# A change to a kernel

A Trainium2 kernel in raw Bass. Each change is traced through the code before it is run; then its result is given, and at the end why.

## The inputs

From the reference program:

~~~python
D_MODEL = 1024
BATCH = 1
SEQ = 256
DEPTH = 1
ATT_HEADS = 8
ATT_KV_HEADS = 2
ATT_HEAD_DIM = 64
ATT_GROUP = ATT_HEADS // ATT_KV_HEADS
WINDOW = 128
BLOCK = 128
ML_HEADS = 4
ML_HEAD_DIM = 128
ML_CHUNK = 64
CONV_WIDTH = 4
MEM_LEN = 256
X_HEADS = 4
X_HEAD_DIM = 128
N_GROUPS = 4
EXPERTS_PER_GROUP = 8
N_EXPERTS = N_GROUPS * EXPERTS_PER_GROUP
TOP_K = 2
D_EXPERT = 512
MOE_BLOCK = 128
EPS = 1e-6
ATT_Q = ATT_HEADS * ATT_HEAD_DIM
ATT_KV = ATT_KV_HEADS * ATT_HEAD_DIM
ML_W = ML_HEADS * ML_HEAD_DIM
MIX_WIDTH = ATT_Q + ML_W
IN_SPLITS = [ATT_Q, ATT_KV, ATT_KV, 2 * ML_W, ML_W, ML_W, 2 * ML_HEADS]
IN_COLS = sum(IN_SPLITS)
IN_OFFSETS = [int(v) for v in np.cumsum(IN_SPLITS)[:-1]]
DEPTH_2 = 2
N_MIXERS = 4
D_FF = 2816
REL_BUCKETS = 32
REL_MAX_DIST = 2048
REL_HEADS = 8
A_HEADS = 8
A_HEAD_DIM = D_MODEL // A_HEADS
IDX_HEADS = 8
IDX_DIM = 64
TOPK_MAX = 256
Q_BLOCK = 128
A_IN = 3 * D_MODEL + IDX_HEADS * IDX_DIM + IDX_DIM + IDX_HEADS
B_CHUNK = 128
B_GROUPS = 8
def setup_inputs(seed=0):
    out = dict(first_inputs(seed))
    for name, value in second_inputs(seed + 1).items():
        if name != "x":
            out[name + "_2"] = value
    return out
def setup_inputs(seed=0):
    import zlib
    import numpy as np
    out = dict(_drawn_inputs(seed))
    spreads = {}
    factors = {'norm_cross': 8.0,
     'norm_mem': 4.162,
     'b_router_group': 16.131,
     'b_router_expert': 4.452,
     'b_b_in_2': 4.06,
     'b_ln_g_2': 3.416,
     'b_ln_b_2': 8.0,
     'norm_ffn': 3.106,
     'b_b_sp_2': 3.334}
    for name, (base, spread) in spreads.items():
        noise = np.random.default_rng([zlib.crc32(name.encode()), seed]).standard_normal(out[name].shape)
        drawn = base * np.exp(spread * noise) if base else spread * noise
        out[name] = __import__('jax').numpy.asarray(drawn.astype(out[name].dtype))
    for name, factor in factors.items():
        out[name] = (out[name] * factor).astype(out[name].dtype)
    return out
~~~

## The kernel

This version passes the check below. Parts that the changes do not touch are left out, as marked.

~~~python
import itertools
import numpy as np
import concourse.bass as bass
from concourse import mybir
from contextlib import ExitStack
F32 = mybir.dt.float32
F32R = mybir.dt.float32r
I32 = mybir.dt.int32
ALU = mybir.AluOpType
ACT = mybir.ActivationFunctionType
AX = mybir.AxisListType
NEG = -1.0e30
# ... lines 13 to 27 left out
T = range(2)
# ... lines 29 to 61 left out
    def up(self, name):
        assert name not in self.now, name
        self.n += self.step
        self.now[name] = self.n
        return self.sem, self.step
    def at(self, name):
        assert not self.known or name in self.known, name
        return self.sem, self.known.get(name, self.step)
# ... lines 70 to 147 left out
    parts, at = weight_parts()
# ... lines 149 to 156 left out
    buffer, left, after, extra = {}, {}, {}, {}
# ... lines 158 to 164 left out
        after[j] = None
# ... lines 166 to 180 left out
    at, oldest = {}, list(OPEN)
# ... lines 182 to 186 left out
    return at, sorted(RINGS, key=lambda p: (oldest.index(RINGS[p]), p))
# ... lines 188 to 192 left out
class Kernel:
    def __init__(self, nc, ctx, a, out, counts):
# ... lines 195 to 203 left out
        self.w_hi, self.w_lo, self.w_used = make("w_hi"), make("w_lo"), make("w_used")
        self.d = {n: make("d_" + n, 16) for n in LANDINGS}
        self.parts, self.at = weight_parts()
# ... lines 207 to 222 left out
        self.buffer, self.left, self.after, self.extra = split_plan(split, self.at["a_out"])
        for x in range(SPLIT):
            self.left[f0 + x] = max(i for i in self.expert if place[i] in SPLITS)
        at = self.place
# ... lines 227 to 233 left out
        self.XT = (at("XTh", 15912, 8, 256, dtype=F32R), at("XTl", 17960, 8, 256, dtype=F32R))
        self.wh = at("wh", 20008, SPLIT, PART, dtype=F32R)
        self.wl = at("wl", 26152, SPLIT, PART, dtype=F32R)
        self.PS = ctx.enter_context(nc.psum_tensor("PS", [128, 4096], F32))
# ... lines 238 to 242 left out
        self.late, self.places, self.before, self.slot = late, late[:, 0:256], late[:, 256:288], late[:, 288:296]
# ... lines 244 to 299 left out
        self.rt, self.both = here("rt", 6080, 2, 36), here("both", 5248, 2, 32, dtype=F32R)
# ... lines 301 to 325 left out
        self.hs = here("hs", 0, 4, 256)
# ... lines 327 to 363 left out
    def bank(self, b, n=512, o=0):
# ... lines 365 to 394 left out
        both = (self.wh[:, b, :], self.wl[:, b, :]) if b < SPLIT else self.more_a
# ... lines 396 to 414 left out
def fill_places(sp, k, some):
    for place, h in some:
        i = k.at["moe"] + OPEN.index(place)
        for ready in opened(k, place, h):
            sp.wait_ge(*ready)
# ... lines 420 to 424 left out
def load_part(sp, k, i):
# ... lines 426 to 430 left out
        both = k.a["wt"][k.part_at[i]:k.part_at[i + 2]].rearrange("(p n) -> p n", p=128)
# ... lines 432 to 435 left out
    if i in k.expert:
        if j == k.at["gate", 0][0]:
            for q in T:
                o = slice(1024 * q, 1024 * q + 1024)
# ... lines 440 to 463 left out
def split_hi(s, k, i):
# ... lines 465 to 469 left out
    s.activation(k.pieces(i)[0], k.raw(i), ACT.Copy).then_inc(*k.w_hi.up(i))
def split_lo(v, k, i):
    if i is None:
        return
    v.wait_ge(*k.w_hi.at(i))
    h, l = k.pieces(i)
    v.tensor_tensor(l, k.raw(i), h.bitcast(F32), ALU.subtract).then_inc(*k.w_lo.up(i))
HALVES = (slice(0, 1024), slice(1024, 2048))
def split_half_hi(s, k, i):
    s.wait_ge(*k.landing(i).at(i))
    s.activation(k.pieces(i)[0][:, HALVES[1]], k.raw(i)[:, HALVES[1]], ACT.Copy).then_inc(*k.w_hi.up(i))
def split_half_lo(v, k, i):
    h, l = [y[:, HALVES[1]] for y in k.pieces(i)]
    v.wait_ge(*k.w_hi.at(i))
    v.tensor_tensor(l, k.raw(i)[:, HALVES[1]], h.bitcast(F32), ALU.subtract).then_inc(*k.w_lo.up(i))
def quarter(x):
    return slice(512 * x, 512 * x + 512)
def quarter_name(i, x):
    return i if x == 3 else f"quarter{i}.{x}"
def split_quarter_hi(s, k, i, x):
    s.wait_ge(*(k.landing(i).at(i) if x > 1 else k.d[f"half{i}"].at(i)))
    s.activation(k.pieces(i)[0][:, quarter(x)], k.raw(i)[:, quarter(x)], ACT.Copy).then_inc(
        *k.w_hi.up(quarter_name(i, x)))
def split_quarter_lo(v, k, i, x):
    h, l = [y[:, quarter(x)] for y in k.pieces(i)]
    v.wait_ge(*k.w_hi.at(quarter_name(i, x)))
    v.tensor_tensor(l, k.raw(i)[:, quarter(x)], h.bitcast(F32), ALU.subtract).then_inc(
# ... lines 497 to 524 left out
def enter_gain(v, k, m, t, nn, ready, landed=None, gain=None, xg=None, x=None):
    if (t, nn) == (0, 0):
        v.wait_ge(*(k.d["gain"].at(m.name) if landed is None else landed))
    v.wait_ge(*ready)
# ... lines 529 to 531 left out
def enter_high(s, k, m, t, h, xt=None, halves=T):
    for nn in halves:
        s.wait_ge(*m.pe.at(f"xt{t}.{nn}"))
        s.activation((k.XT if xt is None else xt)[0][:, 4 * nn:4 * nn + 4, 128 * t:128 * t + 128],
                     k.bank(entry_bank(h, t, nn)).rearrange("p (k i) -> p k i", k=4), ACT.Copy).then_inc(
            *m.s.up(f"xh{t}.{nn}"))
def enter_scalar(s, k, m, t, h, ready, xg=None):
    enter_high(s, k, m, t, h)
    enter_squares(s, k, m, t, ready, xg)
# ... lines 541 to 548 left out
def plain_copy(s, k, t, nn):
    s.wait_ge(*k.moe.pe.at(f"xt{t}.{nn}"))
    s.activation(k.xcol[nn][:, :, 128 * t:128 * t + 128],
                 k.bank(nn).rearrange("p (k i) -> p k i", k=4), ACT.Copy).then_inc(*k.moe.s.up(f"xc{t}.{nn}"))
# ... lines 553 to 555 left out
def half_squares(s, k, nn):
    o = slice(512 * nn, 512 * nn + 512)
# ... lines 558 to 560 left out
def residual_in(s, k, t, nn):
    s.wait_ge(*k.cross.v.at(f"xx{t}.{nn}"))
    s.activation(k.bank(4 + 2 * t + nn), k.X[:, t, 512 * nn:512 * nn + 512], ACT.Copy).then_inc(
        *k.moe.s.up(f"xp{t}.{nn}"))
def enter_squares(s, k, m, t, ready, xg=None):
    s.wait_ge(*ready)
    s.activation((k.xg_ if xg is None else xg)[:, t, :], k.X[:, t, :], ACT.Square,
                 accum_out=k.ss[:, t:t + 1]).then_inc(*m.s.up(f"sq{t}"))
def enter_low(v, k, m, t, h, xt=None, halves=T):
    for nn in halves:
        hi, lo = [x[:, 4 * nn:4 * nn + 4, 128 * t:128 * t + 128] for x in (k.XT if xt is None else xt)]
        v.wait_ge(*m.s.at(f"xh{t}.{nn}"))
        v.tensor_tensor(lo, k.bank(entry_bank(h, t, nn)).rearrange("p (k i) -> p k i", k=4), hi.bitcast(F32),
                        ALU.subtract).then_inc(*m.v.up(f"xl{t}.{nn}"))
# ... lines 575 to 661 left out
def rows_part(pe, k, i, xt, p, nparts, jobs, more=None):
    pe.wait_ge(*k.w_lo.at(i))
    w = k.weights(i)
    for b, t, c0, c1 in jobs:
        for j in range(4):
            kk = 4 * p + j
            edge = kk == 0, kk == 4 * nparts - 1
            if t is None:
                mm = cols_of(pe, k, b, xt, kk, w, j, c0, c1, *edge)
            else:
                mm = rows_of(pe, k.bank(b, c1 - c0), xt, kk, t, w, j, c0, c1, *edge)
    if more is None:
        mm.then_inc(*k.w_used.up(i))
    elif more:
        mm.then_inc(*more)
# ... lines 677 to 698 left out
        pe.matmul(k.bank(b, 128), lhsT=left, rhs=right, start=True, stop=True)
def first_tensor(pe, k):
    m, PS, bank, XT, MT, M = k.first, k.PS, k.bank, k.XT, k.MT, k.memory
# ... lines 702 to 745 left out
    rows_part(pe, k, i + 2, XT, 0, 2, C_JOBS)
    enter_tensor(pe, k, M, 0, MEM_BANKS, k.memg)
    rows_part(pe, k, i + 3, XT, 1, 2, C_JOBS)
# ... lines 749 to 773 left out
    def values(t):
        for h in range(8):
            kv = 64 * (h // 4)
            for j in range(t + 1):
                mm = pe.matmul(bank(6, 64, 64 * h), lhsT=k.pT[:, (t + 1) * h + j, :], rhs=k.va[:, j, kv:kv + 64],
                               start=j == 0, stop=j == t)
        mm.then_inc(*m.pe.up(f"av{t}"))
# ... lines 781 to 798 left out
    values(0)
# ... lines 800 to 807 left out
    values(1)
# ... lines 809 to 826 left out
    rows_part(pe, k, i + 10, XT, 0, 2, rows[0:1], ())
# ... lines 828 to 830 left out
    rows_part(pe, k, i + 10, XT, 0, 2, rows[1:2])
    decay(1)
    forget(0)
    rows_part(pe, k, i + 11, XT, 1, 2, rows[0:1], m.pe.up("og0"))
# ... lines 835 to 837 left out
    rows_part(pe, k, i + 11, XT, 1, 2, rows[1:2])
    pe.wait_ge(*m.s.at("th0"))
    rows_part(pe, k, i + 12, MT, 0, 2, rows[0:1], ())
    pe.wait_ge(*m.s.at("th1"))
    rows_part(pe, k, i + 12, MT, 0, 2, rows[1:2])
# ... lines 843 to 851 left out
    rows_part(pe, k, i + 13, MT, 1, 2, rows)
# ... lines 853 to 972 left out
    pe.wait_ge(*c.v.at("ol0"))
# ... lines 974 to 996 left out
def first_vector(v, k):
    m, PS, bank, XT, M, c = k.first, k.PS, k.bank, k.XT, k.memory, k.cross
# ... lines 999 to 1066 left out
    v.tensor_tensor(lf3, lf3, ga3, ALU.subtract).then_inc(*m.v.up("lf"))
# ... lines 1068 to 1177 left out
    for t in T:
        h, l = [x[:, 0:4, 128 * t:128 * t + 128] for x in XT]
        v.wait_ge(*m.s.at(f"ah{t}"))
        v.tensor_tensor(l, bank(2 + t).rearrange("p (k i) -> p k i", k=4), h.bitcast(F32), ALU.subtract).then_inc(
# ... lines 1182 to 1200 left out
    for t in T:
        h, l = [x[:, 4:8, 128 * t:128 * t + 128] for x in XT]
        v.wait_ge(*m.s.at(f"hh{t}"))
        v.tensor_tensor(l, bank(2 + t).rearrange("p (k i) -> p k i", k=4), h.bitcast(F32), ALU.subtract).then_inc(
# ... lines 1205 to 1239 left out
    def low(t):
        h, l = [x[:, 0:4, 128 * t:128 * t + 128] for x in XT]
        v.wait_ge(*c.s.at(f"oh{t}"))
        v.tensor_tensor(l, bank(t).rearrange("p (h s) -> p h s", h=4), h.bitcast(F32), ALU.subtract).then_inc(
            *c.v.up(f"ol{t}"))
# ... lines 1245 to 1254 left out
    low(0)
# ... lines 1256 to 1261 left out
    low(1)
# ... lines 1263 to 1269 left out
def first_scalar(s, k):
    m, PS, bank, a, XT, M, c = k.first, k.PS, k.bank, k.a, k.XT, k.memory, k.cross
# ... lines 1272 to 1289 left out
    s.activation(k.frow, PS[0:8, 3072:3584], ACT.Copy).then_inc(*m.s.up("frow"))
    split_hi(s, k, k.after[i + 1])
    for t in T:
        s.wait_ge(*m.g.at(f"rs{t}"))
        s.wait_ge(*k.w_used.at(i + 1))
        s.activation(k.vm[:, t, :], bank(4 + t), ACT.Copy, scale=k.rstd[:, t:t + 1]).then_inc(*m.s.up(f"vm{t}"))
# ... lines 1296 to 1318 left out
    def turned(t, b, n0):
        s.wait_ge(*m.pe.at(f"pt{t}.{n0}"))
        s.activation(k.pT[:, n0:n0 + 8, :].rearrange("p a b -> p (a b)"), PS[:, 512 * b:512 * b + 1024],
                     ACT.Copy).then_inc(*m.s.up(f"pT{t}.{n0}"))
# ... lines 1323 to 1332 left out
    s.activation(k.crow, PS[0:4, 3584:3840], ACT.Copy).then_inc(*m.s.up("crow"))
# ... lines 1334 to 1353 left out
    for n in range(3):
        s.wait_ge(*m.pe.at(f"st{n}"))
        s.activation(k.pT[:, 4 * n:4 * n + 4, :].rearrange("p a b -> p (a b)"), bank(TURNED[n]), ACT.Copy).then_inc(
            *m.s.up(f"sT{n}"))
    s.wait_ge(*M.g.at("rs1"))
    for t in T:
        s.activation(k.vc[:, t, :], bank(2 + t), ACT.Copy, scale=k.rstdm[:, t:t + 1]).then_inc(*m.s.up(f"vc{t}"))
    split_hi(s, k, k.after[i + 13])
    split_hi(s, k, k.after[i + 14])
    for t in T:
        s.wait_ge(*m.pe.at(f"at{t}"))
        s.activation(XT[0][:, 0:4, 128 * t:128 * t + 128], bank(2 + t).rearrange("p (k i) -> p k i", k=4),
                     ACT.Copy).then_inc(*m.s.up(f"ah{t}"))
# ... lines 1367 to 1375 left out
    for t in T:
        s.wait_ge(*m.pe.at(f"ht{t}"))
        s.activation(XT[0][:, 4:8, 128 * t:128 * t + 128], bank(2 + t).rearrange("p (k i) -> p k i", k=4),
                     ACT.Copy).then_inc(*m.s.up(f"hh{t}"))
# ... lines 1380 to 1386 left out
    def row(t):
        s.wait_ge(*(k.w_used.at(i + 1) if t else c.pe.at("q0")))
        s.activation(k.qrow[:, t, :], bank(t), ACT.Copy).then_inc(*c.s.up(f"q{t}"))
# ... lines 1390 to 1392 left out
    s.activation(k.upper_r, k.upper, ACT.Copy).then_inc(*k.moe.s.up("upper"))
    row(1)
    s.wait_ge(*c.pe.at("qt1"))
    s.activation(k.qcT[:, :, 128:256], bank(5).rearrange("p (h s) -> p h s", h=4), ACT.Copy).then_inc(*c.s.up("qt1"))
# ... lines 1397 to 1403 left out
    def high(t):
        s.wait_ge(*c.pe.at(f"o{t}"))
        s.activation(XT[0][:, 0:4, 128 * t:128 * t + 128], bank(t).rearrange("p (h s) -> p h s", h=4),
                     ACT.Copy).then_inc(*c.s.up(f"oh{t}"))
    exp_pair(0, 0)
    exp_pair(0, 1)
    for x in T:
        s.wait_ge(*c.pe.at(("ph0", "pt0")[x]))
        s.activation(k.pcT[:, 0, 4 * x:4 * x + 4].rearrange("p a b -> p (a b)"), bank(2 + x), ACT.Copy).then_inc(
            *c.s.up(f"pT0.{x}"))
    exp_pair(1, 0)
    high(0)
    exp_pair(1, 1)
    s.wait_ge(*c.pe.at("pt1"))
    s.activation(k.pcT[:, 1].rearrange("p a b -> p (a b)"), PS[:, 3072:4096], ACT.Copy).then_inc(*c.s.up("pT1"))
    high(1)
# ... lines 1420 to 1485 left out
    m, bank = k.moe, k.bank
# ... lines 1487 to 1563 left out
def chunk_product(pe, k, i, n, b, left, first, final):
    for x in T:
        o = slice(64 * x, 64 * x + 64)
# ... lines 1567 to 1589 left out
    m, bank = k.moe, k.bank
# ... lines 1591 to 1694 left out
def moe_vector(v, k):
    m, bank = k.moe, k.bank
# ... lines 1697 to 1721 left out
        v.tensor_scalar(k.both[:, t], hit[:, t], NEVER, None, ALU.is_gt).then_inc(*m.v.up("both" + p))
# ... lines 1723 to 1728 left out
    def parted(t):
# ... lines 1730 to 1735 left out
        v.tensor_tensor(o12[:, 1, t], k.both[:, t].bitcast(F32), o12[:, 0, t], ALU.subtract).then_inc(*m.v.up(f"o2.{t}"))
# ... lines 1737 to 1760 left out
    v.tensor_tensor(k.gx, k.rt[:, :, 0:4], groups[:, :, 0:1].broadcast_to([128, 2, 4]), ALU.subtract).then_inc(
        *m.v.up("gx"))
    v.tensor_tensor(st[:, 2:4], best[:, :, 1], best[:, :, 0], ALU.subtract).then_inc(*m.v.up("ed"))
# ... lines 1764 to 1783 left out
def slots_ranks(v, k, m, ready, ranks, out, p=""):
    v.wait_ge(*ready)
# ... lines 1786 to 1793 left out
def seats_first(s, k, j):
    s.wait_ge(*k.moe.pe.at(f"xt{j}.0g"))
    for x in range(4):
        one = s.activation(k.xgT[j % 2][:, x, :], k.bank(2, 128, 128 * x), ACT.Copy, scale=k.col("ffn", x))
    one.then_inc(*k.moe.s.up(f"xc{j}.0g"))
def seats_zero(s, k):
    s.wait_ge(*k.moe.pe.at("xt0.1g"))
    for x in range(4):
        one = s.activation(k.xgT[0][:, 4 + x, :], k.bank(3, 128, 128 * x), ACT.Copy, scale=k.col("ffn", 4 + x))
# ... lines 1803 to 1818 left out
def experts_vector(v, k):
    m, bank = k.moe, k.bank
# ... lines 1821 to 1826 left out
    def low(j, nn):
        o = slice(512 * nn, 512 * nn + 512)
        v.wait_ge(*m.s.at(f"yh{j}.{nn}"))
        v.scalar_tensor_tensor(k.y[1][:, o], bank(2 + nn), k.gseat[:, j:j + 1], k.y[0][:, o].bitcast(F32), ALU.mult,
                               ALU.subtract).then_inc(*m.v.up(f"yl{j}.{nn}"))
# ... lines 1832 to 1837 left out
    for j in PAIRS:
        places(j)
        if j:
            low(j - 1, 0)
# ... lines 1842 to 1847 left out
            low(j - 1, 1)
# ... lines 1849 to 1858 left out
    def entered(t, nn):
        o = slice(512 * nn, 512 * nn + 512)
# ... lines 1861 to 1863 left out
    def split_low(x):
        h, l = [y[:, HALVES[x]] for y in k.pieces(a)]
        v.wait_ge(*k.w_hi.at(a if x else "f0"))
        v.tensor_tensor(l, k.raw(a)[:, HALVES[x]], h.bitcast(F32), ALU.subtract).then_inc(*k.w_lo.up(a if x else "f0"))
    split_low(0)
    low(15, 0)
# ... lines 1870 to 1873 left out
    low(15, 1)
# ... lines 1875 to 1898 left out
    m, PS = k.moe, k.PS
# ... lines 1900 to 1913 left out
def experts_scalar(s, k):
    m, bank = k.moe, k.bank
    s.wait_ge(*m.v.at("gseat"))
    def high(j, nn):
        s.wait_ge(*k.w_used.at(k.at["down", j][nn]))
        if j:
            s.wait_ge(*m.pe.at(f"c{j - 1}"))
        s.activation(k.y[0][:, 512 * nn:512 * nn + 512], bank(2 + nn), ACT.Copy,
                     scale=k.gseat[:, j:j + 1]).then_inc(*m.s.up(f"yh{j}.{nn}"))
    def turned(j):
# ... lines 1924 to 1926 left out
        s.activation(k.hT_.rearrange("p k i -> p (k i)"), bank(1), ACT.Copy).then_inc(*m.s.up(f"hc{j}"))
    for j in PAIRS:
        if j:
            turned(j - 1)
        if j == 15:
            s.wait_ge(*k.w_used.at(max(i for i in k.expert if k.lands[i] == "uc")))
            for nn in T:
                s.wait_ge(*m.pe.at(f"fin{4 * nn}"))
                s.activation(k.gfin[:, 512 * nn:512 * nn + 512], bank(2 + nn), ACT.Copy).then_inc(*m.s.up(f"fin{4 * nn}"))
# ... lines 1936 to 1938 left out
        s.activation(k.sg, bank(0), ACT.Silu, scale=k.rseat[:, j:j + 1]).then_inc(*m.s.up(f"si{j}"))
        if j:
            high(j - 1, 0)
            high(j - 1, 1)
# ... lines 1943 to 1945 left out
    def residual(t, nn):
        s.wait_ge(*f.v.at(f"xg{t}.{nn}"))
        s.activation(k.X[:, t, 512 * nn:512 * nn + 512], bank(4 + 2 * t + nn), ACT.Copy).then_inc(*m.s.up(f"x{t}.{nn}"))
    def split_high(x):
        s.wait_ge(*(k.landing(a) if x else k.d["halff"]).at(a))
        s.activation(k.pieces(a)[0][:, HALVES[x]], k.raw(a)[:, HALVES[x]], ACT.Copy).then_inc(
# ... lines 1952 to 1955 left out
    high(15, 0)
# ... lines 1957 to 1960 left out
    high(15, 1)
# ... lines 1962 to 1976 left out
    m, bank = k.rest, k.bank
# ... lines 1978 to 2022 left out
    m, bank = k.rest, k.bank
# ... lines 2024 to 2059 left out
def rest_scalar(s, k):
    m = k.rest
    for t in T:
        s.wait_ge(*m.v.at(f"xg{t}"))
        s.activation(k.xsm[:, t, :], k.xsm[:, t, :], ACT.Copy, scale=k.rstd[:, t:t + 1]).then_inc(*m.s.up(f"xn{t}"))
# ... lines 2065 to 2152 left out
def ffn_tensor(pe, k, m, i, h, nxt):
# ... lines 2154 to 2162 left out
    for c in range(1, 11):
# ... lines 2164 to 2169 left out
        rows_part(pe, k, i + 2 * c, k.XT, 0, 2, jobs)
# ... lines 2171 to 2173 left out
        rows_part(pe, k, i + 2 * c + 1, k.XT, 1, 2, jobs)
# ... lines 2175 to 2184 left out
def ffn_vector(v, k, m, i, h, nxt):
    def turn(c, b):
        for t in T:
            hi, lo = [x[:, 2 * c:2 * c + 2, 128 * t:128 * t + 128] for x in k.hT]
            v.wait_ge(*m.s.at(f"th{c}.{t}"))
            v.tensor_tensor(lo, k.bank(b[t], 256).rearrange("p (k i) -> p k i", k=2), hi.bitcast(F32),
                            ALU.subtract).then_inc(*m.v.up(f"tl{c}.{t}"))
    for c in range(11):
# ... lines 2193 to 2196 left out
        for t in T:
            slot = 2 * (c % 2) + t
            v.wait_ge(*m.s.at(f"si{c}.{t}"))
            v.scalar_tensor_tensor(k.hr[:, slot, :], k.bank(k.gate_bank(m, h, c, t), 256, 256), k.rstd[:, t:t + 1],
                                   k.hs[:, slot, :], ALU.mult, ALU.mult).then_inc(*m.v.up(f"pr{c}.{t}"))
# ... lines 2202 to 2207 left out
def ffn_scalar(s, k, m, i, h, nxt, factor):
    def turn(c, b):
        for t in T:
            s.wait_ge(*m.pe.at(f"ht{c}.{t}"))
            s.activation(k.hT[0][:, 2 * c:2 * c + 2, 128 * t:128 * t + 128],
                         k.bank(b[t], 256).rearrange("p (k i) -> p k i", k=2), ACT.Copy).then_inc(
                *m.s.up(f"th{c}.{t}"))
    for c in range(11):
# ... lines 2216 to 2222 left out
        for t in T:
            if c >= 2:
                s.wait_ge(*m.v.at(f"pr{c - 2}.{t}"))
            s.activation(k.hs[:, 2 * (c % 2) + t, :], k.bank(k.gate_bank(m, h, c, t), 256), ACT.Silu,
# ... lines 2227 to 2245 left out
A_HEADS = ((slice(0, 8),), (slice(0, 4), slice(4, 8)))
# ... lines 2247 to 2257 left out
            mm.then_inc(*k.w_used.up(i + p))
        elif p:
            mm.then_inc(*m.pe.up(f"{name}.{c}"))
def a_tensor(pe, k, nxt):
    m, PS, XT, bank = k.A, k.PS, k.XT, k.bank
    i = k.at["a_in"]
    first_rows(pe, k, m, i, 4)
    a_columns(pe, k, i + 2, 0, "qi", None)
    pe.wait_ge(*m.v.at("diag"))
    for t in T:
        mm = pe.matmul(bank(3, 128, 128 * t), lhsT=k.ones, rhs=k.diag[:, t, :], start=True, stop=True)
    mm.then_inc(*m.pe.up("rb"))
    a_columns(pe, k, i + 2, 1, "qi", None)
    pe.wait_ge(*k.w_lo.at(i + 4))
    for kk in range(8):
        mm = cols_of(pe, k, 2, XT, kk, k.weights(i + 4), kk, 0, 72, kk == 0, kk == 7)
    mm.then_inc(*k.w_used.up(i + 4))
    def index(b, t, n0, n1):
        for n in range(n0, n1):
            h = head_at(n)
            lo = 64 * (h % 2)
            mm = pe.matmul(PS[:, 512 * b + A_W[t] * (n - n0):512 * b + A_W[t] * (n - n0 + 1)],
                           lhsT=k.qi[lo:lo + 64, h // 2, 128 * t:128 * t + 128],
                           rhs=(k.ki2 if lo else k.ki)[lo:lo + 64, 0:A_W[t]], start=True, stop=True)
        mm.then_inc(*m.pe.up(f"ix{t}.{n0}"))
    i += 5
    a_columns(pe, k, i, 0, "q0", "qi")
    pe.wait_ge(*m.v.at("rb"))
    pe.wait_ge(*m.v.at("ki"))
    for t in T:
        mm = pe.transpose(bank(3, 8, 8 * t), k.ki[64:72, 128 * t:128 * t + 128], k.ident[64:72, 64:72])
    mm.then_inc(*m.pe.up("wi"))
    pe.wait_ge(*m.v.at("va1"))
    pe.wait_ge(*k.d["ki"].at("ki"))
    index(0, 0, 0, 8)
    a_columns(pe, k, i, 1, "q0", "qi")
    pe.wait_ge(*m.s.at("re0.0"))
    index(0, 1, 0, 4)
    a_columns(pe, k, i + 2, 0, "q1", "q0")
    pe.wait_ge(*m.v.at("wi"))
    index(2, 1, 4, 8)
    a_columns(pe, k, i + 2, 1, "q1", "q0")
    for p in T:
        a_columns(pe, k, i + 4, p, "k0", "q1")
    for p in T:
        a_columns(pe, k, i + 6, p, "k1", "k0")
    def scores(t):
        n = 512 // A_W[t]
        pe.wait_ge(*m.s.at("ident"))
        pe.wait_ge(*m.v.at(f"mask{t}"))
        for b in range(8 // n):
            pe.matmul(bank(4 * t + b).rearrange("p (h s) -> p h s", h=n), lhsT=k.ident_r,
                      rhs=k.mk[t].unsqueeze(1).broadcast_to([128, n, A_W[t]]), start=True, stop=False)
            for h in range(n * b, n * b + n):
                mm = pe.matmul(PS[:, 2048 * t + A_W[t] * h:2048 * t + A_W[t] * (h + 1)],
                               lhsT=k.qA[:, h, 128 * t:128 * t + 128], rhs=k.kA[:, h, 0:A_W[t]], start=False,
                               stop=h == n * b + n - 1)
            if t and b % 2:
                mm.then_inc(*m.pe.up(f"sc1.{b // 2}"))
        if t == 0:
            mm.then_inc(*m.pe.up("sc0.0"))
    def turn(t, b, n0):
        for n in range(n0, n0 + 8):
            h, j = (n, 0) if t == 0 else (n // 2, n % 2)
            mm = pe.transpose(PS[:, 512 * b + 128 * (n - n0):512 * b + 128 * (n - n0 + 1)],
                              k.La[t][:, h, 128 * j:128 * j + 128], k.ident)
        mm.then_inc(*m.pe.up(f"pt{t}.{n0}"))
    def values(t, b, h0, h1):
        for h in range(h0, h1):
            for j in range(t + 1):
                n = (t + 1) * h + j
                mm = pe.matmul(PS[:, 512 * b + 128 * h:512 * b + 128 * h + 128],
                               lhsT=k.vA[:, j, 128 * h:128 * h + 128], rhs=k.pa[t][:, 128 * n:128 * n + 128],
                               start=j == 0, stop=j == t)
        return mm
    pe.wait_ge(*m.v.at("k1.3"))
    pe.wait_ge(*m.s.at("re1.0"))
    scores(0)
    pe.wait_ge(*m.s.at("re1.4"))
    rows_part(pe, k, i + 8, XT, 0, 2, [(2 + t, t, 0, 512) for t in T])
# ... lines 2338 to 2347 stand in the diff
    pe.wait_ge(*m.v.at("p1.1"))
    turn(1, 6, 8)
    i = k.at["a_out"]
    def out(p, t):
        nn = p // 2
        if t == 0:
            pe.wait_ge(*k.w_lo.at(i + p))
        w = k.weights(i + p)
        for j in range(4):
            kk = 4 * (p % 2) + j
            mm = rows_of(pe, bank(4 + 2 * t + nn), XT, kk, t, w, j, 0, 512, kk == 0, kk == 7)
        if t:
# ... lines 2360 to 2369 stand in the diff
    for p in range(4):
        out(p, 1)
        if p == 1:
            enter_tensor(pe, k, nxt, 0, 0)
def a_vector(v, k, nxt):
    m, PS, XT, bank = k.A, k.PS, k.XT, k.bank
    i = k.at["a_in"]
    v.wait_ge(*m.g.at("rs1"))
    for t in T:
        v.tensor_scalar(k.diag[:, t, :], k.ident, k.rstd[:, t:t + 1], None, ALU.mult).then_inc(
            *m.v.up(("diag0", "diag")[t]))
    split_lo(v, k, k.after[i])
    v.wait_ge(*k.w_used.at(i + 1))
    for t in T:
        v.tensor_scalar(k.vA[:, t, 0:512], bank(t), k.rstd[:, t:t + 1], None, ALU.mult).then_inc(*m.v.up(f"va{t}"))
    split_lo(v, k, k.after[i + 1])
    v.wait_ge(*m.pe.at("rb"))
    v.tensor_copy(k.rb, bank(3, 256)).then_inc(*m.v.up("rb"))
    split_lo(v, k, k.after[i + 2])
    v.wait_ge(*m.v.at("rb"))
    def leave(name, c, dst, last):
        v.wait_ge(*(k.w_used.at(last) if c == 3 else m.pe.at(f"{name}.{c}")))
# ... lines 2392 to 2400 stand in the diff
    rel = k.La
    def index(t, n):
        h = 8 * t + head_at(n)
        if n == 0:
            v.wait_ge(*m.s.at(f"re{t}.0"))
            v.wait_ge(*m.v.at("wi"))
            v.tensor_scalar(k.sc[t], rel[t][:, 0, :], k.wi[:, h:h + 1], None, ALU.mult).then_inc(*m.v.up(f"ix{t}.0"))
            return
        if n == 4 and t:
            v.wait_ge(*m.s.at("re1.4"))
        v.wait_ge(*m.v.at(f"ix{t}.{n - 1}"))
        v.scalar_tensor_tensor(k.sc[t], rel[t][:, n, :], k.wi[:, h:h + 1], k.sc[t], ALU.mult, ALU.add).then_inc(
            *m.v.up(f"ix{t}.{n}"))
    def begin(t):
        v.wait_ge(*m.v.at(f"ix{t}.7"))
        v.tensor_tensor(k.sc[t], k.sc[t], k.causal[:, t, 0:A_W[t]], ALU.add).then_inc(*m.v.up(f"rp{t}.-1"))
    def choose(t, r):
        w = [x[:, 0:A_W[t]] for x in (k.w0, k.w1)]
        cur = w[(r - 1) % 2] if r else k.sc[t]
        v.wait_ge(*m.v.at(f"rp{t}.{r - 1}"))
        v.max(k.best, cur).then_inc(*m.v.up(f"mx{t}.{r}"))
        v.wait_ge(*m.v.at(f"mx{t}.{r}"))
        v.match_replace(w[r % 2], k.best, cur, GONE).then_inc(*m.v.up(f"rp{t}.{r}"))
    def hide(t):
        cur = k.w1[:, 0:A_W[t]]
        v.wait_ge(*m.v.at(f"rp{t}.7"))
        v.tensor_scalar(cur, cur, -2.0e38, None, ALU.is_gt).then_inc(*m.v.up(f"gt{t}"))
        v.wait_ge(*m.v.at(f"gt{t}"))
        v.scalar_tensor_tensor(k.mk[t], cur, NEG, k.causal[:, t, 0:A_W[t]], ALU.mult, ALU.add).then_inc(
            *m.v.up(f"mask{t}"))
    i += 5
    split_lo(v, k, k.after[i])
    for n in range(8):
        index(0, n)
    begin(0)
    for c in range(4):
        leave("q0", c, k.qA[:, c, :], i + 1)
        choose(0, c)
    split_lo(v, k, k.after[i + 1])
    for r in range(4, 8):
        choose(0, r)
    hide(0)
    split_lo(v, k, k.after[i + 2])
    for c in range(4):
        leave("q1", c, k.qA[:, 4 + c, :], i + 3)
        index(1, c)
    split_lo(v, k, k.after[i + 3])
    for n in range(4, 8):
        index(1, n)
    begin(1)
    choose(1, 0)
    split_lo(v, k, k.after[i + 4])
    for c in range(4):
        leave("k0", c, k.kA[:, c, :], i + 5)
    for r in range(1, 4):
        choose(1, r)
# ... lines 2457 to 2466 stand in the diff
        p, hs = f"{t}.{x}", A_HEADS[t][x]
        sc = PS[:, 2048 * t:2048 * t + 8 * A_W[t]].rearrange("p (h s) -> p h s", h=8)
        v.wait_ge(*m.pe.at("sc" + p))
        v.wait_ge(*k.d["bt"].at(1))
        v.scalar_tensor_tensor(k.La[t][:, hs], sc[:, hs], 128 ** -0.5, k.BT[t][:, hs], ALU.mult, ALU.add).then_inc(
            *m.v.up("La" + p))
        v.wait_ge(*m.v.at("La" + p))
        v.tensor_reduce(m8[t][:, hs], k.La[t][:, hs], AX.X, ALU.max).then_inc(*m.v.up("Lm" + p))
        v.wait_ge(*m.v.at("Lm" + p))
        v.tensor_scalar(m8[t][:, hs], m8[t][:, hs], -1.0, None, ALU.mult).then_inc(*m.v.up("Ln" + p))
    def shares(t, x):
        p, hs = f"{t}.{x}", A_HEADS[t][x]
        v.wait_ge(*m.s.at("ex" + p))
        v.reciprocal(d8[t][:, hs], d8[t][:, hs]).then_inc(*m.v.up("dr" + p))
# ... lines 2481 to 2503 stand in the diff
    low(1)
    split_lo(v, k, k.extra[i])
    for nn in T:
        v.wait_ge(*m.pe.at(f"d0.{nn}"))
        add_rows(v, k, m, f"x0.{nn}", 0, nn, 4 + nn)
        enter_gain(v, k, nxt, 0, nn, m.v.at(f"x0.{nn}"))
    split_lo(v, k, k.after[i])
    v.wait_ge(*k.w_used.at(i + 1))
    add_rows(v, k, m, "x1.0", 1, 0, 6)
    enter_gain(v, k, nxt, 1, 0, m.v.at("x1.0"))
    enter_vector(v, k, nxt, 0, 0)
    for p in (1, 2):
        split_lo(v, k, k.after[i + p])
    v.wait_ge(*k.w_used.at(i + 3))
    add_rows(v, k, m, "x1.1", 1, 1, 7)
    enter_gain(v, k, nxt, 1, 1, m.v.at("x1.1"))
    enter_vector(v, k, nxt, 1, 0)
    split_lo(v, k, k.after[i + 3])
def a_scalar(s, k, nxt):
    m, PS, XT = k.A, k.PS, k.XT
    def relu(t, b, n0, n1):
        s.wait_ge(*m.pe.at(f"ix{t}.{n0}"))
        s.activation(k.La[t][:, n0:n1, :].rearrange("p h s -> p (h s)"),
                     PS[:, 512 * b:512 * b + A_W[t] * (n1 - n0)], ACT.Relu).then_inc(*m.s.up(f"re{t}.{n0}"))
    def exps(t, x):
        s.wait_ge(*m.v.at(f"Ln{t}.{x}"))
        for h in range(A_HEADS[t][x].start, A_HEADS[t][x].stop):
            ex = s.activation(k.La[t][:, h, :], k.La[t][:, h, :], ACT.Exp, bias=k.mx[:, 8 * t + h:8 * t + h + 1],
                              accum_out=k.dn[:, 8 * t + h:8 * t + h + 1])
        ex.then_inc(*m.s.up(f"ex{t}.{x}"))
    def turned(t, b, n0):
# ... lines 2535 to 2545 stand in the diff
    s.activation(k.ident_r, k.ident, ACT.Copy).then_inc(*m.s.up("ident"))
    for p in range(4, 6):
        split_hi(s, k, k.after[i + p])
    relu(0, 0, 0, 8)
    split_hi(s, k, k.after[i + 6])
    relu(1, 0, 0, 4)
    split_hi(s, k, k.after[i + 7])
    relu(1, 2, 4, 8)
    for p in range(8, 13):
        split_hi(s, k, k.after[i + p])
    exps(0, 0)
    split_hi(s, k, k.after[i + 13])
# ... lines 2558 to 2564 stand in the diff
    i = k.at["a_out"]
    high(1)
    split_hi(s, k, k.extra[i])
    split_hi(s, k, k.after[i])
    enter_scalar(s, k, nxt, 0, 0, m.v.at("x0.1"))
    split_hi(s, k, k.after[i + 1])
    split_hi(s, k, k.after[i + 2])
    enter_scalar(s, k, nxt, 1, 0, m.v.at("x1.1"))
    split_hi(s, k, k.after[i + 3])
def a_gpsimd(g, k):
    m = k.A
    g.wait_ge(*k.f0.v.at("x1.1"))
    for t in T:
        src = bass.AP(tensor=k.toep.tensor, offset=255 - 128 * t, ap=[[511, 128], [65536, 8], [1, A_W[t]]])
        g.dma_start(k.BT[t], src).then_inc(*k.d["bt"].up(t))
    enter_gpsimd(g, k, m)
    load_gain(g, k, k.f1, k.a["norm_g_2"][0, 2], m.v.at("xg1.1"))
    g.wait_ge(*m.v.at("ki"))
    g.dma_start(k.ki2[64:128, :], k.ki[0:64, :]).then_inc(*k.d["ki"].up("ki"))
B_BANKS = ((4, 5), (6, 7), (2, 3), (0, 1))
MIXED_AFTER = {1: (0, 1), 2: (2,), 3: (3,), 4: (4, 5)}
def b_tensor(pe, k, nxt):
    m, bank, XT = k.B, k.bank, k.XT
    i = k.at["b_in"]
    first_rows(pe, k, m, i, 0)
    pe.wait_ge(*k.d["wsp"].at("wsp"))
    for q in T:
        for j in range(4):
            mm = pe.transpose(bank(q, 128, 128 * j), k.wsp[:, 4 * q + j, :], k.ident)
        mm.then_inc(*m.pe.up(f"wst{q}"))
    pe.wait_ge(*k.d["bcol"].at(2))
    pe.transpose(bank(2, 72), k.rows[0:72, :], k.ident[0:72, 0:72]).then_inc(*m.pe.up("bcol"))
    pe.wait_ge(*m.v.at("diag1"))
    for t in T:
        mm = pe.matmul(bank(3, 128, 128 * t), lhsT=k.ones, rhs=k.diagb[:, t, :], start=True, stop=True)
    mm.then_inc(*m.pe.up("rb"))
    for n in range(1, 6):
        jobs = [(B_BANKS[n % 4][t], t, 0, 512) for t in T]
        if n == 2:
            pe.wait_ge(*m.v.at("bcol"))
            pe.wait_ge(*m.v.at("rb"))
        if n == 3:
            pe.wait_ge(*m.s.at("wsum"))
        if n >= 4:
            pe.wait_ge(*m.v.at(f"z{n - 4}.1"))
        for p in range(2):
            rows_part(pe, k, i + 2 * n + p, XT, p, 2, jobs)
        if n == 1:
            pe.wait_ge(*m.v.at("wst1"))
            for q in T:
                mm = pe.matmul(bank(q), lhsT=k.ones, rhs=k.wst[:, 4 * q:4 * q + 4, :].rearrange("p a b -> p (a b)"),
                               start=True, stop=True)
            mm.then_inc(*m.pe.up("wsum"))
    def mixed(n):
        pe.wait_ge(*m.v.at(f"ln{n}.1"))
        if n >= 2:
            pe.wait_ge(*m.v.at(f"g{n - 2}.3"))
        for j in range(4):
            for t in T:
                mm = pe.matmul(bank(2 * (n % 2) + j // 2, 128, 256 * (j % 2) + 128 * t),
                               lhsT=k.vv[:, n, t, 128 * j:128 * j + 128], rhs=k.wst[:, (4 * n + j) // 3, :], start=True,
                               stop=True)
        mm.then_inc(*m.pe.up(f"mix{n}"))
    i += 12
    z4, z5 = m.v.at("z4.1"), m.v.at("z5.1")
    for n in range(6):
        past = [m.v.at(f"u{n - 1}.{c}") for c in range(4)] if n else (z4, z4, z5, z5)
        for p in range(2):
            columns_part(pe, k, m, i + 2 * n + p, p, XT, (4, 5, 6, 7), f"u{n}", past)
        if n == 0:
            pe.wait_ge(*m.v.at("z3.1"))
        for x in MIXED_AFTER.get(n, ()):
            mixed(x)
    i = k.at["b_out"]
    pe.wait_ge(*m.v.at("g5.3"))
    for p in range(9):
        if p % 2 == 0:
            pe.wait_ge(*m.v.at(f"yl{p // 2}"))
        deep_step(pe, k, i + p, k.yT, p, 24, 0)
    pe.wait_ge(*m.v.at("yl5"))
    deep_tail(pe, k, m, i, k.yT, 24, 0, nxt)
def b_vector(v, k, nxt):
    m, bank = k.B, k.bank
# ... lines 2648 to 2683 left out
    def normal(n):
        for t in T:
            v.wait_ge(*m.g.at(f"sd{t}"))
            v.tensor_scalar(k.vv[:, n, t, :], k.vv[:, n, t, :], k.mv[:, 2 * t:2 * t + 1], k.mv[:, 2 * t + 1:2 * t + 2],
                            ALU.subtract, ALU.mult).then_inc(*m.v.up(f"ln{n}.{t}"))
# ... lines 2689 to 2712 left out
    def low(n):
        h, l = [x[:, 4 * n:4 * n + 4, :] for x in k.yT]
        v.wait_ge(*m.s.at(f"yh{n}"))
        v.tensor_tensor(l, k.uT[:, 4 * n:4 * n + 4, :], h.bitcast(F32), ALU.subtract).then_inc(*m.v.up(f"yl{n}"))
    i += 12
    for n in range(6):
# ... lines 2719 to 2721 left out
        if n == 5:
            low(4)
# ... lines 2724 to 2738 left out
        if n == 2:
# ... lines 2740 to 2742 left out
            low(0)
        if n == 3:
# ... lines 2745 to 2747 left out
            low(1)
        if n == 4:
# ... lines 2750 to 2752 left out
            low(2)
# ... lines 2754 to 2756 left out
            low(3)
    product(5)
    low(5)
# ... lines 2760 to 2763 left out
def b_scalar(s, k, nxt):
    m = k.B
    i = k.at["b_in"]
    for n in range(6):
# ... lines 2768 to 2772 left out
        if n == 1:
            s.wait_ge(*m.pe.at("wsum"))
            s.activation(k.wsum.rearrange("p a b -> p (a b)"), k.PS[:, 0:1024], ACT.Copy).then_inc(*m.s.up("wsum"))
# ... lines 2776 to 2782 left out
    def high(n):
        s.wait_ge(*m.v.at(f"y{n}"))
        s.activation(k.yT[0][:, 4 * n:4 * n + 4, :], k.uT[:, 4 * n:4 * n + 4, :], ACT.Copy).then_inc(*m.s.up(f"yh{n}"))
    i += 12
    for n in range(6):
        if n == 5:
            high(3)
        split_hi(s, k, k.after[i + 2 * n])
        if n == 5:
            high(4)
        split_hi(s, k, k.after[i + 2 * n + 1])
        turned(n)
        if 2 <= n < 5:
            high(n - 2)
    high(5)
# ... lines 2798 to 2862 left out
def scalar_program(s, k):
# ... lines 2864 to 2879 left out
    for nn, total in enumerate((k.ss, k.ss2)):
        o = slice(512 * nn, 512 * nn + 512)
# ... lines 2882 to 2886 left out
    s.activation(k.xg_[:, 1, 512:1024], k.xg_[:, 1, 512:1024], ACT.Copy, scale=k.rstd[:, 1:2]).then_inc(
# ... lines 2888 to 2959 left out
    arrays.update(in_cst=cst, in_hot=hot, in_zero=np.zeros((1, 1024), np.float32), in_wt=packed_weights(inputs))
# ... lines 2961 to 2969 left out
~~~

## The check

Each version is built for the chip and then run in the instruction-level simulator with its race detector on. The run must end, and the outputs must be finite and agree with the reference within bounds. A version can fail by a data race, a semaphore race, a deadlock, NaN or inf, wrong values, a read of memory that it has not written, or a refusal by the build. The simulator fills memory that was never written with NaN and refuses most reads of bytes that still belong to an earlier tile.

## Change 1, to the kernel above

~~~diff
--- before.py
+++ after.py
@@ -2338,10 +2338,11 @@
     scores(1)
     pe.wait_ge(*m.v.at("p0.0"))
     turn(0, 0, 0)
-    rows_part(pe, k, i + 9, XT, 1, 2, [(2 + t, t, 0, 512) for t in T])
+    rows_part(pe, k, i + 9, XT, 1, 2, [(2, 0, 0, 512)], m.pe.up("vb0"))
+    rows_part(pe, k, i + 9, XT, 1, 2, [(3, 1, 0, 512)])
     pe.wait_ge(*m.s.at("pa0.0"))
     values(0, 0, 0, 4)
-    pe.wait_ge(*m.v.at("vb1"))
+    pe.wait_ge(*m.v.at("vb0"))
     values(0, 0, 4, 8).then_inc(*m.pe.up("o0"))
     pe.wait_ge(*m.v.at("p1.0"))
     turn(1, 2, 0)
@@ -2360,10 +2361,11 @@
             mm.then_inc(*k.w_used.up(i + p))
         elif p % 2:
             mm.then_inc(*m.pe.up(f"d0.{nn}"))
-    pe.wait_ge(*m.v.at("ol0"))
+    pe.wait_ge(*m.v.at("ol0.0"))
     out(0, 0)
     pe.wait_ge(*m.s.at("pa1.8"))
     values(1, 2, 0, 8).then_inc(*m.pe.up("o1"))
+    pe.wait_ge(*m.v.at("ol0.1"))
     for p in range(1, 4):
         out(p, 0)
     pe.wait_ge(*m.v.at("ol1"))
@@ -2392,9 +2394,9 @@
         v.tensor_tensor(dst, bank(4 + c, 256), k.rb, ALU.mult).then_inc(*m.v.up(f"{name}.{c}"))
     for c in range(4):
         leave("qi", c, k.qi[:, c, :], i + 3)
-    split_lo(v, k, k.after[i + 3])
     v.wait_ge(*k.w_used.at(i + 4))
     v.tensor_tensor(k.ki[0:72, :], PS[0:72, 1024:1280], k.rb[0:72, :], ALU.mult).then_inc(*m.v.up("ki"))
+    split_lo(v, k, k.after[i + 3])
     split_lo(v, k, k.after[i + 4])
     v.wait_ge(*m.pe.at("wi"))
     v.tensor_scalar(k.wi, bank(3, 16), 8 ** -0.5 / 8, None, ALU.mult).then_inc(*m.v.up("wi"))
@@ -2457,10 +2459,9 @@
     split_lo(v, k, k.after[i + 5])
     for r in range(4, 7):
         choose(1, r)
-    split_lo(v, k, k.after[i + 6])
+    choose(1, 7)
     for c in range(4):
         leave("k1", c, k.kA[:, 4 + c, :], i + 7)
-    choose(1, 7)
     hide(1)
     m8, d8 = [[x[:, 8 * t:8 * t + 8] for t in T] for x in (k.mx, k.dn)]
     def logits(t, x):
@@ -2481,23 +2482,27 @@
         v.wait_ge(*m.v.at("dr" + p))
         v.tensor_tensor(k.La[t][:, hs], k.La[t][:, hs], wide(d8[t][:, hs], hs.stop - hs.start, A_W[t]),
                         ALU.mult).then_inc(*m.v.up("p" + p))
-    def low(t):
-        h, l = [x[:, :, 128 * t:128 * t + 128] for x in XT]
-        v.wait_ge(*m.s.at(f"oh{t}"))
-        v.tensor_tensor(l, PS[:, 1024 * t:1024 * t + 1024].rearrange("p (h s) -> p h s", h=8), h.bitcast(F32),
-                        ALU.subtract).then_inc(*m.v.up(f"ol{t}"))
+    def low(t, hs=slice(0, 8), x=""):
+        h, l = [y[:, hs, 128 * t:128 * t + 128] for y in XT]
+        v.wait_ge(*m.s.at(f"oh{t}{x}"))
+        v.tensor_tensor(l, PS[:, 1024 * t:1024 * t + 1024].rearrange("p (h s) -> p h s", h=8)[:, hs], h.bitcast(F32),
+                        ALU.subtract).then_inc(*m.v.up(f"ol{t}{x}"))
     logits(0, 0)
+    split_lo(v, k, k.after[i + 6])
     split_lo(v, k, k.after[i + 7])
     shares(0, 0)
     logits(1, 0)
     logits(1, 1)
     shares(1, 0)
-    v.wait_ge(*k.w_used.at(i + 9))
-    for t in T:
+    def second_values(t, ready):
+        v.wait_ge(*ready)
         v.tensor_scalar(k.vA[:, t, 512:1024], bank(2 + t), k.rstd[:, t:t + 1], None, ALU.mult).then_inc(
             *m.v.up(f"vb{t}"))
+    second_values(0, m.pe.at("vb0"))
     shares(1, 1)
-    low(0)
+    second_values(1, k.w_used.at(i + 9))
+    for x in T:
+        low(0, slice(4 * x, 4 * x + 4), f".{x}")
     split_lo(v, k, k.after[i + 8])
     split_lo(v, k, k.after[i + 9])
     i = k.at["a_out"]
@@ -2535,11 +2540,12 @@
         s.wait_ge(*m.pe.at(f"pt{t}.{n0}"))
         s.activation(k.pa[t][:, 128 * n0:128 * n0 + 1024], PS[:, 512 * b:512 * b + 1024], ACT.Copy).then_inc(
             *m.s.up(f"pa{t}.{n0}"))
-    def high(t):
-        s.wait_ge(*m.pe.at(f"o{t}"))
-        s.activation(XT[0][:, :, 128 * t:128 * t + 128],
-                     PS[:, 1024 * t:1024 * t + 1024].rearrange("p (h s) -> p h s", h=8), ACT.Copy).then_inc(
-            *m.s.up(f"oh{t}"))
+    def high(t, hs=slice(0, 8), x=""):
+        if x != ".1":
+            s.wait_ge(*m.pe.at(f"o{t}"))
+        s.activation(XT[0][:, hs, 128 * t:128 * t + 128],
+                     PS[:, 1024 * t:1024 * t + 1024].rearrange("p (h s) -> p h s", h=8)[:, hs], ACT.Copy).then_inc(
+            *m.s.up(f"oh{t}{x}"))
     i = k.at["a_in"]
     for p in range(4):
         split_hi(s, k, k.after[i + p])
@@ -2558,7 +2564,8 @@
     turned(0, 0, 0)
     exps(1, 0)
     exps(1, 1)
-    high(0)
+    for x in T:
+        high(0, slice(4 * x, 4 * x + 4), f".{x}")
     turned(1, 2, 0)
     turned(1, 6, 8)
     split_hi(s, k, k.after[i + 14])
~~~

### Trace

1. Hunks in order.
 - PE 2338: the part `i + 9` product becomes two calls, bank 2 (`vb0` on `m.pe`) and bank 3 (`w_used`). The wait before `values(0, 0, 4, 8)` drops from vector `vb1` to vector `vb0`.
 - PE 2360: `ol0` becomes `ol0.0` before `out(0, 0)`, and `ol0.1` before `out(1..3, 0)`.
 - Vector 2392: `split_lo(after[i + 3])` moves behind the `ki` product.
 - Vector 2457: `choose(1, 7)` moves before the `k1` leaves; `split_lo(after[i + 6])` goes away here.
 - Vector 2481: `low` takes a head range; `split_lo(after[i + 6])` returns after `logits(0, 0)`; the `vA` second half is cut into `second_values(0)`, then `shares(1, 1)`, then `second_values(1)`.
 - Scalar 2535 and 2558: `high` takes a head range and `high(0)` is issued twice, as `.0` and `.1`.

2. The two `rows_part` calls. Both start with the wait on `w_lo` of `i + 9`, and the second finds it met. Call one has job `(2, 0, 0, 512)`: four matmuls, kk = 4..7, into bank 2, closing at kk 7, then `m.pe.up("vb0")`. Call two does bank 3 and raises `w_used` of `i + 9` once. Is a name raised twice? `up` asserts against repeats; `w_used` is raised only by the second call, since `more` is not None in the first. Matmuls complete in program order per the Trainium skill's TensorE page, so `vb0` covers the whole bank 2 sum. The accumulation in bank 3 was opened by part `i + 8`, and bank 2 work does not touch it. Closed.

3. Does `second_values(0, m.pe.at("vb0"))` read the right things? It reads `bank(2)` after PE `vb0`, while PE may be writing bank 3: different banks. It writes `k.vA[:, 0, 512:1024]`. `values(0, 0, 4, 8)` reads j = 0 only, h = 4..7, so columns 512 to 1024 of row 0, which is what vector `vb0` covers. `values(0, 0, 0, 4)` reads columns 0 to 512, from `va0`. Data for o0 is correct.

4. The removed wait on `vb1` also covered whatever PE did afterwards. What comes next on PE is
 `pe.wait_ge(*m.v.at("p1.0"))`, `turn(1, 2, 0)`.
 In `turn(1, 2, 0)`, b = 2, n0 = 0, n = 0..7, writing `PS[:, 1024 + 128 * n ...]`. For n = 0: columns 1024..1151, bank 2. For n = 3: 1408..1535, bank 2. For n = 4: 1536..1663, bank 3. For n = 7: 1920..2047, bank 3. So the last four transposes overwrite bank 3.
 Who still reads bank 3? `second_values(1, k.w_used.at(i + 9))` reads `bank(2 + 1)`, columns 1536..2047, for `k.vA[:, 1, 512:1024]`.

5. Is that read ordered before the write? Vector queue after the change: `logits(0, 0)`, two `split_lo`, `shares(0, 0)` (raises `p0.0`), `logits(1, 0)`, `logits(1, 1)`, `shares(1, 0)` (raises `p1.0`), `second_values(0)` (raises `vb0`), `shares(1, 1)` (raises `dr1.1`, `p1.1`), `second_values(1)` (raises `vb1`). The vector counter rises in that order: p1.0 < vb0 < dr1.1 < p1.1 < vb1.
 PE before `turn(1, 2, 0)` has waited at most for `vb0` from this list; `p1.0` is lower and already met. Nothing in between: `values(0, 0, 4, 8)` waits for nothing else, and `pa0.0` comes from scalar, whose `turned(0, 0, 0)` depends on `pt0.0`, not on vector `vb1`. Thus PE can issue the bank 3 transposes when vector `vb0` arrives.

6. Can another engine carry the order? `second_values(1)` waits only for `w_used` of `i + 9`, which precedes `turn` on PE and gives write-then-read for the product, not read-before-overwrite. Before its read, the vector also runs `shares(1, 1)`: it waits for scalar `ex1.1`, a reciprocal on `d8`, and a multiply over heads 4..7 by 256 columns. That puts a long stretch of vector work (1024 elements a lane in the multiply) between `vb0` and the read. PE has only four value matmuls and four bank 2 transposes to do before touching bank 3. So the transposes not only lack an order but will usually land first; `vA` row 1 then takes transposed attention shares in place of values. The next PE wait, `p1.1` before `turn(1, 6, 8)`, comes after the overwrite and is itself below `vb1`.

7. Was the order there before? Old PE waited for `vb1` ahead of `values(0, 0, 4, 8)`, and `turn(1, 2, 0)` follows in program order, so both bank reads were finished. That removed wait was the only link. Bank 2 remains safe: its read is the one that raises `vb0`.

8. Remaining places. `values(1, 2, 0, 8)` reads `vA[:, 1, 512:1024]`: PE first waits for `ol0.0`, raised on vector after `second_values(1)`, so that read is covered.
 `low(0, .0)` reads heads 0..3, bank 0, after `oh0.0`; scalar's `.1` reads bank 1 then. Different banks. `.1` skips the `o0` wait, but `.0` on the same queue already waited for that PE count. `out(0, 0)` uses kk = 0..3, matching `ol0.0`; `out(1, 0)` uses kk = 4..7, matching `ol0.1`. Closed by the two waits.

9. Moved splits. Vector order among `split_lo` calls is unchanged (`i+3` before `i+4`, `i+6` before `i+7`), so the `w_lo` counts keep their order. Could the later split of `after[i + 6]` block PE? `logits(0, 0)` needs `sc0.0`, and PE issues `scores(0)` before parts `i + 8` and `i + 9`. The plan giving `after` is left out; a block would need `after[i + 6]` to be a part used before `scores(0)`, whereas `i + 7` is the only later one there. With `wh` at 20008 and `wl` at 26152 holding several parts each, nothing printed points to that. `ki` before `split_lo(after[i + 3])` asks similarly that part `i + 4` not be `after[i + 3]`; again no printed line shows it.
 `choose(1, 7)` earlier still follows `rp1.6` and precedes `hide(1)`, which waits `rp1.7`. Closed.

10. Weighing. The bank 3 overwrite by `turn(1, 2, 0)` against the vector read in `second_values(1)` is unordered on every schedule and sits on the same bytes, all 128 partitions. The simulator's race detector should meet it before any wrong value reaches an output. A hang through the unseen split plan is only possible in principle. The forecast is a data race on PSUM bank 3.

Verdict before the run: it fails with a data race (chance of passing: 3 in 100).

### Result

The version failed with a data race.

~~~text
PsumBankConflict: PSUM bank conflict (core 0): DVE READ(PS) and the earlier PE WRITE(PS) both use PSUM bank 3, partitions 0-31, and nothing orders them: the earlier instruction is PE instruction #3852 and engine DVE is only synchronized with PE instructions through #3837.
Prior Instruction I-7692 :  PE Matmult out=[dt.float32@PS_set+1792:[[4096, 128], [1, 128]]] in=[dt.float32@cst_49_set:[[1828, 128], [1, 128]], dt.float32@La1_176_set+768:[[2048, 128], [1, 128]]] start_tensor_calc=True stop_tensor_calc=True is_transpose=True tile_size=(128, 128) tile_position=(0, 0) 
Current Instruction I-13913 : DVE TensorScalarPtr wait:S[s_w_used]>=168 out=[dt.float32@vA_165_set+1536:[[2048, 128], [1, 512]]] in=[dt.float32@PS_set+1536:[[4096, 128], [1, 512]], dt.float32@small_54_set+71:[[504, 128], [1, 1]]] op0=AluOpType.mult reverse0=False op1=AluOpType.bypass reverse1=False apply_transpose=False is_tensor_scalar_addr=False is_scalar_tensor_tensor=False is_tensor_tensor_scan=False negate_second_output=False  update:S[s_A_vector]++1
~~~

## Trying a fix

Steps 4 to 6 found it: PE #3852 writes `PS_set+1792`, the n = 6 transpose of `turn(1, 2, 0)`, while DVE reads `PS_set+1536` after `w_used` 168, synchronized only through #3837. PE needs vector `vb1` before that turn; the earlier `vb0` wait for `o0` can stay.

~~~diff
--- before.py
+++ after.py
@@ -2346,4 +2346,5 @@
     values(0, 0, 4, 8).then_inc(*m.pe.up("o0"))
     pe.wait_ge(*m.v.at("p1.0"))
+    pe.wait_ge(*m.v.at("vb1"))
     turn(1, 2, 0)
     pe.wait_ge(*m.v.at("p1.1"))
~~~

Vector raises `vb1` on completing its bank 3 read, so every transpose of `turn(1, 2, 0)` follows that read. No cycle is visible: `vb1` needs `w_used` of `i + 9`, already issued on PE, and `ex1.1`, whose exponentials need `Ln1.1` and not this turn. No count changes. The remaining risk is a second fault hidden behind the first, in the head-range halves of `high` and `low` or in the moved splits, whose plan is left out. Chance of passing: 90 in 100.

The patched version passed the check.

The run confirms that the `vb1` wait orders the bank 3 read before the transposes and closes no cycle; it was simulated, not run on a chip. The patch cures the fault and keeps the change's `vb0` wait for `o0`. It orders more than the fault needs: the bank 2 transposes also wait for `vb1`, and so for `shares(1, 1)`. Another place to mend, not run, is a `vb1` wait between n = 3 and n = 4 of that turn.

## Why change 1 failed

The rule is that a PE write that reuses a PSUM bank has to be ordered, directly or through other waits, after another engine's earlier accesses to that bank on the same 32-partition quadrants, here the vector read; a wait that orders the product before that read does not order the read before the next write. Before the change, `vb1` ahead of `values(0, 0, 4, 8)` did this for all later PE work.

A chip would be harmed if the transposes overtake or overlap the read: the Trainium skill's PSUM page says colliding accesses raise an error and colliding reads mostly get wrong data, and an early overwrite gives wrong values. Not run on a chip.

The trace in hindsight. The forecast was right. Steps 4 and 5 decided it: the transposes n = 4..7 reuse bank 3, and PE has waited only up to `vb0`. Step 2 says "four matmuls, kk = 4..7"; the printed loop makes four `rows_of` calls, whose body is left out, so the matmul count is a guess. In step 6, that the transposes "will usually land first" is a timing guess; in the reported run the transpose was the earlier instruction. Step 9 rested on the left-out `after` plan. The patched version keeps the moved `split_lo` calls and the split `low(0)` and `high(0)`, so those doubts are settled for the simulator.

To carry over. When a wait is narrowed from the last of several results to the first, check every later read and write on the waiting engine against the accesses the old wait also covered, here the transposes that write PSUM bank 3 against the vector read of it.
